# A change to a kernel

A Trainium2 kernel in raw Bass. Each change is traced through the code before it is run; then its result is given, and at the end why.

## The inputs

From the reference program:

~~~python
D_MODEL = 2048
BATCH = 1
SEQ = 512
DEPTH = 1
N_MIXERS = 4
N_SWA = (DEPTH + 3) // N_MIXERS
N_RWKV = (DEPTH + 2) // N_MIXERS
N_MLSTM = (DEPTH + 1) // N_MIXERS
N_FOX = DEPTH // N_MIXERS
SWA_HEAD_DIM = 64
SWA_HEADS = D_MODEL // SWA_HEAD_DIM
SWA_KV_HEADS = SWA_HEADS // 8
SWA_GROUP = SWA_HEADS // SWA_KV_HEADS
SWA_WIDTH = SWA_HEADS * SWA_HEAD_DIM
SWA_KV_WIDTH = SWA_KV_HEADS * SWA_HEAD_DIM
SWA_IN = 2 * SWA_WIDTH + 2 * SWA_KV_WIDTH
SWA_WINDOW = 128
SWA_BLOCK = 128
REL_BUCKETS = 32
REL_MAX_DIST = 128
RWKV_HEAD_DIM = 64
RWKV_HEADS = D_MODEL // RWKV_HEAD_DIM
RWKV_DECAY_LORA = 96
RWKV_AAA_LORA = 96
RWKV_N_MIX = 6
MLSTM_HEADS = 8
MLSTM_V_DIM = D_MODEL // MLSTM_HEADS
MLSTM_QK_DIM = MLSTM_V_DIM // 2
MLSTM_QK_WIDTH = MLSTM_HEADS * MLSTM_QK_DIM
MLSTM_V_WIDTH = MLSTM_HEADS * MLSTM_V_DIM
MLSTM_IN = 2 * MLSTM_QK_WIDTH + 3 * MLSTM_V_WIDTH + 2 * MLSTM_HEADS
MLSTM_CHUNK = 128
FOX_HEAD_DIM = 64
FOX_HEADS = D_MODEL // FOX_HEAD_DIM
FOX_BLOCK = 128
def setup_inputs(seed=0):
    out = dict(first_inputs(seed))
    for name, value in second_inputs(seed + 1).items():
        if name != "x":
            out[name + "_2"] = value
    return out
def setup_inputs(seed=0):
    import zlib
    import numpy as np
    out = dict(_drawn_inputs(seed))
    spreads = {}
    factors = {'swa_norm': 4.766,
     'swa_q_gain': 8.0,
     'swa_k_gain': 8.0,
     'swa_sinks': 8.0,
     'attn_norm_w_2': 4.489,
     'diff_subln_w_2': 7.967,
     'mla_q_norm_w_2': 8.0,
     'mla_kv_norm_w_2': 8.0,
     'final_norm_w_2': 2.865}
    for name, (base, spread) in spreads.items():
        noise = np.random.default_rng([zlib.crc32(name.encode()), seed]).standard_normal(out[name].shape)
        drawn = base * np.exp(spread * noise) if base else spread * noise
        out[name] = __import__('jax').numpy.asarray(drawn.astype(out[name].dtype))
    for name, factor in factors.items():
        out[name] = (out[name] * factor).astype(out[name].dtype)
    return out
~~~

## The kernel

This version passes the check below. Parts that the changes do not touch are left out, as marked.

~~~python
from contextlib import ExitStack
import math
import numpy as np
import concourse.bass as bass
from concourse import mybir
F32 = mybir.dt.float32
F32R = mybir.dt.float32r
ALU = mybir.AluOpType
ACT = mybir.ActivationFunctionType
AX = mybir.AxisListType
P = 128
D = 2048
S = 512
NT = S // P
KC = D // P
CW = 512
# ... lines 17 to 44 left out
ORDER = [0, 1, 2, 3, 8, 9, 10, 11, 12, 13, 14, 15, 4, 5, 6, 7]
H1 = {"out1": [8, 9, 10, 11, 12, 13, 14, 15], "out2": [8, 9, 10, 11, 4, 5, 6, 7]}
H2 = {"out1": [4, 5, 6, 7, 0, 1, 2, 3], "out2": [12, 13, 14, 15, 0, 1, 2, 3]}
NTH = {"out1": 0, "out2": 1}
# ... lines 49 to 83 left out
def build(nc, a, out):
    with ExitStack() as ctx:
# ... lines 86 to 98 left out
        def sem(name):
            return ctx.enter_context(nc.semaphore(name))
# ... lines 101 to 104 left out
        x_nat = over("x_nat", [P, NT, D], B_HI)
# ... lines 106 to 149 left out
        meta_nat = over("meta_nat", [META, D], SETA + 24576)
        meta_sq = over("meta_sq", [META, D], SETA + 57344)
# ... lines 152 to 206 left out
        ss_2, r_3 = sb("ss_2", [P, NT]), sb("r_3", [P, NT])
        sums_of = {"out1": over("sf_1", [P, 4, 4, HALF], MISC), "out2": over("sf_2", [P, 4, 4, HALF], MISC + 12416)}
        sx_hi = over("sx_hi", [P, 2, 8, HALF], SETA, F32R)
        sx_lo = over("sx_lo", [P, 2, 8, HALF], SETA + 16384, F32R)
        sy_hi = over("sy_hi", [P, 2, 8, HALF], SETA + 32768, F32R)
        sy_lo = over("sy_lo", [P, 2, 8, HALF], SETA + 49152, F32R)
        wl_hi = over("wl_hi", [P, 8, CW], SETA, F32R)
        wl_lo = over("wl_lo", [P, 8, CW], SETA + 16384, F32R)
        wl_raw = over("wl_raw", [P, 8, CW], SETA + 16384)
        we_hi = over("we_hi", [P, 4, CW], SETA + 32768, F32R)
        we_lo = over("we_lo", [P, 4, CW], SETA + 40960, F32R)
        h2_last = over("h2_last", [P, NT, CW], SETA + 49152)
        w_final = over("w_final", [P, D], SETA + 57344)
        ss_h = sb("ss_h", [P, NT, 3])
        turned_b = work
        c_p, c_d, c_w, c_22 = stage[:, 0:2], stage[:, 2:4], work[:, 0:2], work[:, 2:4]
        h2 = over("h2", [P, 3, NT, CW], MISC)
        acc = [ctx.enter_context(nc.psum_tensor(f"acc{t}", [P, CW], F32)) for t in range(NT)]
        sc2 = ctx.enter_context(nc.psum_tensor("sc2", [P, 2 * CW], F32))
        sc = [sc2[:, 0:CW], sc2[:, CW:2 * CW]]
        turn = [ctx.enter_context(nc.psum_tensor(f"turn{t}", [P, CW], F32)) for t in range(2)]
        o_ps = turn[1]
        x1_d = nc.dram_tensor("x1_d", (S, D), F32).ap()
        kv_d = nc.dram_tensor("kv_d", (KEYS, D), F32).ap()
        qa_d = nc.dram_tensor("qa_d", (S, HEADS * VD), F32).ap()
        qb_d = nc.dram_tensor("qb_d", (S, HEADS * QB), F32).ap()
        kvb_d = nc.dram_tensor("kvb_d", (KEYS, D), F32).ap()
        gate_d = nc.dram_tensor("gate_d", (S, CW), F32).ap()
        sum_d = {c: nc.dram_tensor(f"sum_{c}", (8, P, 4, CW), F32).ap() for c in NTH}
        row_d = nc.dram_tensor("row_d", (KVH * GROUP, SKEW + 1, BIAS_W), F32).ap()
        s_w0, s_gain_in = sem("s_w0"), sem("s_gain_in")
        s_raw = [sem(f"s_raw{i}") for i in range(2)]
        s_raw_2nd = [sem(f"s_raw_2nd{i}") for i in range(2)]
        s_hi, s_lo, s_used = sem("s_hi"), sem("s_lo"), sem("s_used")
        s_acc, s_evac = sem("s_acc"), sem("s_evac")
        s_turned, s_turn_hi, s_turn_lo = sem("s_turned"), sem("s_turn_hi"), sem("s_turn_lo")
        s_x = [sem(f"s_x_in{j}") for j in range(len(X_AT) - 1)]
        s_small, s_ident = sem("s_small"), sem("s_ident")
        s_half, s_rel = sem("s_half"), sem("s_rel")
        s_row_ps, s_row, s_row_d = sem("s_row_ps"), sem("s_row"), sem("s_row_d")
        s_bias = sem("s_bias")
        s_var, s_root = sem("s_var"), sem("s_root")
        ROOT_X, ROOT_K, ROOT_Q, ROOT_M, ROOT_2, ROOT_KV, ROOT_CQ, ROOT_O, ROOT_3 = 1, 2, 3, 11, 12, 13, 14, 15, 17
        s_d = sem("s_d")
        s_kn, s_qn, s_kdup = sem("s_kn"), sem("s_qn"), sem("s_kdup")
        s_qturn, s_qhi, s_qT = sem("s_qturn"), sem("s_qhi"), sem("s_qT")
        s_score, s_m, s_p = sem("s_score"), sem("s_m"), sem("s_p")
        s_tr, s_pT, s_pv, s_o = sem("s_tr"), sem("s_pT"), sem("s_pv"), sem("s_o")
        s_silu, s_og = sem("s_silu"), sem("s_og")
        s_xin, s_x1, s_x1d, s_x1back = sem("s_xin"), sem("s_x1"), sem("s_x1d"), sem("s_x1back")
        s_xr = [sem(f"s_xr{j}") for j in range(2)]
        s_x1sq = sem("s_x1sq")
        s_small2, s_out = sem("s_small2"), sem("s_out")
        s_meta_in, s_mturn, s_metaF, s_metaH, s_metaT = (sem("s_" + n) for n in ("meta_in", "mturn", "metaF", "metaH", "metaT"))
        s_meta, s_mtmp, s_mevac, s_mstage, s_mst = (sem("s_" + n) for n in ("meta", "mtmp", "mevac", "mstage", "mst"))
        s_kpe, s_kpe_ps, s_kpeT, s_ckvm = sem("s_kpe"), sem("s_kpe_ps"), sem("s_kpeT"), sem("s_ckvm")
        s_short = [sem(f"s_short{i}") for i in range(2)]
        s_st, s_gld, s_zero = sem("s_st"), sem("s_gld"), sem("s_zero")
        s_lam, s_alibi, s_fin_w, s_x1in, s_h2, s_fin = (sem("s_" + n) for n in ("lam", "alibi", "fin_w", "x1in", "h2", "fin"))
        s_qp_hi = sem("s_qp_hi")
        s_km_in, s_km_ps, s_km = sem("s_km_in"), sem("s_km_ps"), sem("s_km")
# ... lines 268 to 274 stand in the diff
        s_lastacc, s_p1, s_x1pair, s_comb = sem("s_lastacc"), sem("s_p1"), sem("s_x1pair"), sem("s_comb")
        class Attend:
            def __init__(self, kind):
                self.mla = kind == "mla"
                self.comps = 1 if self.mla else 2
                self.batches = 3 if self.mla else 2
                self.turn_after, self.values_after = (3, 5) if self.mla else (4, 6)
                self.ld_qk = [sem(f"s_{kind}_ld_qk{i}") for i in range(2)]
                self.ld_v = [sem(f"s_{kind}_ld_v{i}") for i in range(2)]
                (self.rope, self.full, self.free, self.score, self.m, self.p, self.w, self.pv, self.o, self.slope) = (
                    sem(f"s_{kind}_{n}") for n in ("rope", "full", "free", "score", "m", "p", "w", "pv", "o", "slope"))
        MLA, DIFF = Attend("mla"), Attend("diff")
        class Link:
            base, n = 0, 0
        link = Link()
        def after(eng, ins):
            link.n += 1
            ins.then_inc(s_d, 1)
            eng.wait_ge(s_d, link.base + link.n)
        x2 = a["x"]
        FIRST, SECOND = 32, 24
        PAIR = FIRST + SECOND
        SPLIT, SUMMED = 0, 1
        B, E, kind, number, raw_at, loads = {}, {}, [], [], [], []
        lows, raws, tiles = [0, 0], [0, 0], [0] * 8
        def load(which, n):
            slot = len(loads) % 2
            raws[slot] += 16 * (which == SPLIT)
            for i in range(n):
                kind.append(which)
                number.append(lows[which])
                tiles[4 * slot + i] += 16 * (which == SUMMED)
                raw_at.append((slot, i, raws[slot] if which == SPLIT else tiles[4 * slot + i]))
                lows[which] += 1
            loads.append((slot, which, lows[which]))
        for c in (*range(10), "out1", *range(12, 33), "out2", 35):
            B[c] = len(kind)
            if c in NTH:
                for q in range(PAIR // 4):
                    load(SUMMED, 4)
                continue
            E[c] = len(E)
            if c == 35:
                for n in range(EARLY_WL):
                    kind.append(None)
                    number.append(n)
                    raw_at.append(None)
            if c in range(19, 22):
                load(SPLIT, 4)
            elif c in range(22, 26):
                if c % 2 == 0:
                    load(SPLIT, 4)
                else:
                    B[c] -= 2
            else:
                for q in range((KC - EARLY_WL if c == 35 else KC) // 4):
                    load(SPLIT, 4)
        F_LAST = B[35]
        def free_slot(eng, g):
            if g >= 2:
# ... lines 335 to 337 left out
                else:
                    eng.wait_ge(s_wlo, n)
        def free_tile(eng, f):
            if kind[f - 8] == SPLIT:
                eng.wait_ge(s_lo, 8 + number[f - 8] + 1)
            else:
                eng.wait_ge(s_wlo, number[f - 8] + 1)
        def wait_low(eng, f):
            if kind[f] == SPLIT:
                eng.wait_ge(s_lo, 8 + number[f] + 1)
            elif kind[f] == SUMMED:
                eng.wait_ge(s_wlo, number[f] + 1)
            else:
                eng.wait_ge(s_lastlo, number[f] + 1)
        def w_at(f):
            n = f - F_LAST
            if n < 0 or EARLY_WL <= n < EARLY_WL + 4:
                return w_hi[:, f % 4], w_lo[:, f % 4]
            if n < EARLY_WL:
                return wl_hi[:, n], wl_lo[:, n]
            return we_hi[:, n - 12], we_lo[:, n - 12]
        def raw_of(f):
            if kind[f] is None:
                return wl_raw[:, number[f]]
            slot, i, _ = raw_at[f]
            return w_raw[:, slot, i]
        last_bank = [acc[2], acc[3], turn[0], turn[1]]
        def unit_time(u):
            return 12 + 3 * u
        def turn_time(A, head, b):
            if head == 0:
                return 6 + b
            return 12 * head + ((2, 5, 7)[b] if A.mla else (5, 8)[b])
        def score_at(A, u, comp):
            return CW - BANK_CUT if u % NT == NT - 1 else CW * (u % NT % 2 if A.mla else comp)
        def head_T(b, h):
            head = 2 * (b - 1) + h
            return (qT_a, qT_b)[head // 4][:, head % 4]
        block = ctx.enter_context(nc.Block())
        @block.sync
        def _(sp):
            w_in = a["swa_w_in"].rearrange("(q k p) c -> p q k c", p=P, k=4)
            w_out = a["swa_w_out"].rearrange("(q k p) c -> p q k c", p=P, k=4)
            w_out2 = a["w_out"].rearrange("(q k p) c -> p q k c", p=P, k=4)
            def small(dst, src):
                sp.dma_start(dst, src).then_inc(s_small, 16)
            group = [0]
            def next_slot():
                g = group[0]
                group[0] += 1
                free_slot(sp, g)
                return loads[g][0]
            def load_chunk(w, col, quads=(0, 1, 2, 3)):
                for rows in quads:
                    slot = next_slot()
                    sp.dma_start(w_raw[:, slot], w[:, rows, :, col:col + CW]).then_inc(s_raw[slot], 16)
            def load_pair(c, w):
                w_rows = w.rearrange("(k p) (c w) -> k p c w", p=P, w=CW)
                def load_tile(p, src):
                    slot, i, _ = raw_at[B[c] + p]
                    free_tile(sp, B[c] + p)
                    sp.dma_start(w_raw[:, slot, i], src).then_inc(s_tile[4 * slot + i], 16)
                group[0] += PAIR // 4
                for m in range(8):
                    load_tile(4 * m, w_rows[H1[c][m], :, 1])
                    if m == 0:
                        sp.wait_ge(s_sum2[c], 4 * 32)
                        sp.wait_ge(s_sum4[c], 4 * 16)
                    for j in range(3):
                        load_tile(4 * m + j + 1, sum_d[c][m, :, j])
                for m in range(8):
# ... lines 409 to 418 stand in the diff
            load_x(0)
            load_x(1)
            sp.dma_start(w_raw[:, next_slot(), 1:4], w_in[:, 0, 1:4, 2048:2048 + CW]).then_inc(s_raw[0], 16)
            load_x(2)
            load_x(3)
            load_chunk(w_in, 2048, quads=(1,))
            load_x(4)
            load_x(5)
            load_chunk(w_in, 2048, quads=(2, 3))
            small(rel[0:32, :], a["rel_bias"])
            small(marks[:], a["t5_marks"])
            small(sinks[:], a["swa_sinks"].partition_broadcast(P))
            small(gain_qk[:, 0], a["swa_q_gain"].partition_broadcast(P))
            small(gain_qk[:, 1], a["swa_k_gain"].partition_broadcast(P))
            for i in range(4):
                load_chunk(w_in, i * CW)
            for i in range(4):
                load_chunk(w_in, i * CW + 2560)
            small(gain_2[:], a["attn_norm_w"])
            load_chunk(w_out, 0)
            load_pair("out1", a["swa_w_out"])
            load_chunk(w_out, 3 * CW)
            for dst, name in ((gain_cq, "mla_q_norm_w"), (gain_ckv, "mla_kv_norm_w"), (cos, "cos"), (sin, "sin"),
                              (cos_m, "cos_m"), (sin_m, "sin_m"), (slopes, "slopes")):
                sp.dma_start(dst[:] if name not in ("cos", "sin") else dst[:].rearrange("p t d -> p (t d)"),
                             a[name]).then_inc(s_small2, 16)
            sp.dma_start(subln[:], a["diff_subln_w"].partition_broadcast(P)).then_inc(s_small2, 16)
            sp.wait_ge(s_row_d, 16)
            sp.dma_start(mask[:], a["mask"]).then_inc(s_small2, 16)
            w_in2 = a["w_in"].rearrange("(q k p) c -> p q k c", p=P, k=4)
            load_chunk(w_in2, 4608)
            load_chunk(w_in2, 4096)
            for i in range(4):
                load_chunk(w_in2, i * CW + 1024)
            w_uq = a["w_uq"].rearrange("(k p) c -> p k c", p=P)
            w_ukv = a["w_ukv"].rearrange("(k p) c -> p k c", p=P)
            for j in range(3):
                slot = next_slot()
                sp.dma_start(w_raw[:, slot], w_uq[:, :, j * CW:(j + 1) * CW]).then_inc(s_raw[slot], 16)
            for j in range(2):
                slot = next_slot()
                sp.dma_start(w_raw[:, slot, 0:2], w_ukv[:, :, 2 * j * CW:(2 * j + 1) * CW]).then_inc(s_raw[slot], 16)
                sp.dma_start(w_raw[:, slot, 2:4], w_ukv[:, :, (2 * j + 1) * CW:(2 * j + 2) * CW]).then_inc(s_raw_2nd[j], 16)
            for i in range(2):
                load_chunk(w_in2, i * CW)
            for i in range(2):
                load_chunk(w_in2, i * CW + 4928)
            for i in range(2):
                load_chunk(w_in2, i * CW + 3072)
            load_chunk(w_out2, 0, quads=[k // 4 for k in ORDER[::4]])
            load_pair("out2", a["w_out"])
            load_chunk(w_out2, 3 * CW, quads=[ORDER[n] // 4 for n in (8, 12)])
            for t in range(NT):
                rows = out[t * P:(t + 1) * P, :].rearrange("p (c w) -> p c w", c=4)
                first = 0 if t < NT - 1 else 2
                sp.wait_ge(s_fin, 2 * t + 1)
                sp.dma_start(rows[:, first:3], h2[:, first:3, t]).then_inc(s_out, 16)
                sp.wait_ge(s_fin, 2 * t + 2)
                sp.dma_start(rows[:, 3], h2_last[:, t]).then_inc(s_out, 16)
            sp.wait_ge(s_out, 16 * (2 * NT + 1))
        @block.tensor
        def _(pe):
# ... lines 481 to 623 left out
            def project_pair(c, straight):
# ... lines 625 to 644 left out
                for m in range(8):
                    for j in range(3):
                        p = FIRST + 3 * m + j
# ... lines 648 to 828 left out
                        pe.wait_ge(s_km, 1)
            ready_at, turned_at = {}, {}
            for i in range(2):
                attend_body(MLA, i, 26)
            pe.wait_ge(MLA.o, 2 * NU + 1)
            pe.wait_ge(s_km_in, 16)
            for h in range(HEADS):
                last = nc.tensor.transpose(turn[1][:, h * META:(h + 1) * META], diff_km[:, h * VD:(h + 1) * VD],
                                           ident[0:META, 0:META])
            last.then_inc(s_km_ps, 1)
            for i in range(2):
                attend_body(DIFF, i, 28)
            pe.wait_ge(DIFF.o, 2 * NU + 1)
            def gate_turn(b, f, og, src=stage):
                if f == 0:
                    pe.wait_ge(s_og, og)
                turn4(b + f, f % 2, [src[:, t, f * P:(f + 1) * P] for t in range(NT)])
            for k in range(KC):
                for t in range(NT):
                    project(30, k, t, setA_hi, setA_lo)
                if 5 <= k < 9:
                    gate_turn(54, k - 5, 5)
                if 9 <= k < 13:
                    gate_turn(58, k - 9, 6, gate_0)
            for k in range(KC):
                for t in range(NT):
                    project(31, k, t, setA_hi, setA_lo)
                if 9 <= k < 13:
                    gate_turn(62, k - 9, 7)
            pe.wait_ge(s_turn_lo, 66 + EARLY)
            for k in range(KC):
                if 7 <= k < 11:
                    gate_turn(66, k - 7, 8)
                if k >= 12:
                    pe.wait_ge(s_turn_lo, 66 + (k - 12) + 1 + EARLY)
                for t in range(NT):
                    project(32, k, t, setB_hi, setB_lo, kc=ORDER[k])
            project_pair("out2", 32)
            def project_last(n, t):
                rows, bank = slice(t * P, (t + 1) * P), last_bank[t]
                if n == 0:
                    if t < 2:
                        pe.wait_ge(s_dif, 2 + t + 1)
                    else:
                        pe.wait_ge(s_comb, 8 + t - 1)
                if t == 0:
                    wait_low(pe, F_LAST + n)
                wh, wl = w_at(F_LAST + n)
                mm(bank[:], setB_hi[:, ORDER[n], rows], wh, start=(n == 0), stop=False)
                mm(bank[:], setB_hi[:, ORDER[n], rows], wl, start=False, stop=False)
                last = mm(bank[:], setB_lo[:, ORDER[n], rows], wh, start=False, stop=(n == KC - 1))
                if n == KC - 1:
                    last.then_inc(s_lastacc, 1)
            for n in range(KC):
                for t in range(2):
                    project_last(n, t)
            for t in range(2, NT):
                for n in range(KC):
                    project_last(n, t)
        @block.scalar
# ... lines 889 to 895 stand in the diff
                    if kind[f] == SUMMED:
                        act.wait_ge(s_tile[4 * slot + i], target)
                    elif i == 0:
                        act.wait_ge(s_raw[slot], target)
                    done = s_hi if kind[f] == SPLIT else s_whi
                if f in (B[22], B[24]):
                    act.wait_ge(s_raw_2nd[(f - B[22]) // 4], 16)
                if f < F_LAST:
                    act.wait_ge(s_used, f + 1)
                elif f >= F_LAST + EARLY_WL:
                    act.wait_ge(s_used, f - EARLY_WL + 1 if f < F_LAST + 12 else F_LAST + 4)
                nc.scalar.activation(w_at(f)[0], raw_of(f), ACT.Copy).then_inc(done, 1)
            def split_hi(c, k):
                make_hi(B[c] + k + AHEAD)
            def evacuate(c, scale, end=None, cols=CW, dst=stage):
                end = B[c] + KC if end is None else end
                for n, t in enumerate((2, 3, 0, 1) if c == 12 else range(NT)):
                    if n < NT - 1:
                        act.wait_ge(s_acc, 3 * E[c] + n + 1)
                    else:
                        act.wait_ge(s_used, end + 4)
                    nc.scalar.activation(dst[:, t, 0:cols], acc[t][:, 0:cols], ACT.Copy,
                                         scale=scale[:, t:t + 1] if scale is not None else 1.0).then_inc(s_evac, 1)
            def evacuate_meta(m, cols=CW):
                act.wait_ge(s_meta, m + 1)
                nc.scalar.activation(tmp_m[:, 0:cols], sc[0][32:32 + META, 0:cols], ACT.Copy).then_inc(s_mtmp, 1)
            def stored(chunk):
                act.wait_ge(s_short[chunk % 2], 16 * ((chunk - 18) // 2 + 1))
            def store(c, dst, col, m=None, src=stage, signal=s_st):
                cols = slice(col, col + CW)
                act.wait_ge(s_evac, 4 * E[c] + 8)
                act.dma_start(dst[0:S, :].rearrange("(t p) c -> p t c", p=P)[:, :, cols], src[:]).then_inc(signal, 16)
                if m is not None:
                    cols = slice(col, col + CW)
                    act.wait_ge(s_mstage, m + 1)
                    act.dma_start(dst[S:KEYS, cols], stage_m[:]).then_inc(s_mst, 16)
            def turn_hi(b, bank, dst, gain):
                act.wait_ge(s_turned, b + 1)
                nc.scalar.activation(dst, turn[bank][:], ACT.Copy, scale=gain).then_inc(s_turn_hi, 1)
            act.dma_start(w_raw[:, 0, 0], a["swa_w_in"][0:P, 2048:2048 + CW]).then_inc(s_w0, 16)
            act.dma_start(gain_in[:], a["swa_norm"]).then_inc(s_gain_in, 16)
            act.sem_inc(s_evac, 4)
            act.sem_inc(MLA.free, 1)
            act.sem_inc(DIFF.free, 1)
            act.wait_ge(s_ident, 2)
            nc.scalar.activation(warmed[:], ident[:, 0:1], ACT.Copy)
            act.wait_ge(s_w0, 16)
            nc.scalar.activation(w_hi[:, 0], w_raw[:, 0, 0], ACT.Copy).then_inc(s_hi, 1)
            act.wait_ge(s_gain_in, 16)
            turn_hi(0, 0, setA_hi[:, 0], gain_in[:, 0:1])
            act.wait_ge(s_raw[0], 16)
            for f in range(1, AHEAD):
                nc.scalar.activation(w_hi[:, f], w_raw[:, 0, f], ACT.Copy).then_inc(s_hi, 1)
            for k in range(KC):
                if k + 1 < KC:
                    turn_hi(k + 1, (k + 1) % 2, setA_hi[:, k + 1], gain_in[:, k + 1:k + 2])
                split_hi(0, k)
            act.wait_ge(s_root, ROOT_X)
            evacuate(0, r_x)
            act.wait_ge(s_row_ps, 1)
# ... lines 956 to 1038 left out
            def keep_p1(c):
                for i in range(2):
                    if i == 0:
                        act.wait_ge(s_prod, 7 * NTH[c] + 1)
                    else:
                        act.wait_ge(s_used, B[c] + FIRST - 4 + 5)
# ... lines 1045 to 1059 left out
            for p in range(AHEAD + 1, PAIR + AHEAD):
# ... lines 1061 to 1065 left out
                if FIRST <= p < PAIR and (p - FIRST) % 3 == 0:
                    load_xr((p - FIRST) // 12, (p - FIRST) // 3 % 4)
                if p == FIRST:
# ... lines 1069 to 1071 left out
                if p == FIRST + 20:
# ... lines 1073 to 1235 left out
            act.wait_ge(DIFF.pv, 2 * NU + EARLY)
            act.dma_start(gate_0[:], gate_d.rearrange("(t p) c -> p t c", p=P)).then_inc(s_gld, 16)
            for k in range(KC):
                split_hi(30, k)
                if k == 0:
                    act.wait_ge(s_evac, 4 * E[29] + 8)
                    gate_sigmoid2()
                if k == 2:
                    act.wait_ge(s_gld, 16)
                    act.wait_ge(s_og, 5)
                    gate_sigmoid2(gate_0)
                if 5 <= k < 9:
                    turn_hi(54 + k - 5, (k - 5) % 2, setB_hi[:, 12 + k - 5], 1.0)
                if 9 <= k < 13:
                    turn_hi(58 + k - 9, (k - 9) % 2, setB_hi[:, 8 + k - 9], 1.0)
            evacuate(30, r_2)
            for k in range(KC):
                split_hi(31, k)
                if k == 0:
                    act.wait_ge(s_evac, 4 * E[30] + 8)
                    act.wait_ge(s_sf, 3)
                    gate_sigmoid2()
                if 9 <= k < 13:
                    turn_hi(62 + k - 9, (k - 9) % 2, setB_hi[:, k - 9], 1.0)
            evacuate(31, r_2)
            def load_x1(c):
                cols = slice(c * CW, (c + 1) * CW)
                act.dma_start(h2[:, c], x1_d.rearrange("(t p) c -> p t c", p=P)[:, :, cols]).then_inc(s_x1in, 16)
            def load_x1_tile(c, t):
                cols, tiles = slice(c * CW, (c + 1) * CW), slice(t, t + 1)
                act.dma_start(h2[:, c, tiles], x1_d.rearrange("(t p) c -> p t c", p=P)[:, tiles, cols]).then_inc(s_x1pair, 16)
            def square(n, src, total, junk=None):
                if n >= 12:
                    act.wait_ge(s_sq, n - NT + 1)
                nc.scalar.activation(x_in[:, n % NT] if junk is None else junk, src, ACT.Square, accum_out=total).then_inc(s_sq, 1)
            for k in range(KC):
                split_hi(32, k)
                if k == 0:
                    act.wait_ge(s_evac, 4 * E[31] + 8)
                    gate_sigmoid2()
                if k == 1:
                    act.wait_ge(s_used, B[32] + 4)
                    split_s("out2", 0)
                if 7 <= k < 11:
                    turn_hi(66 + k - 7, (k - 7) % 2, setB_hi[:, 4 + k - 7], 1.0)
                if k == 8:
                    load_x1(0)
                if k == 11:
                    split_s("out2", 1)
            begin_pair("out2", 32)
            for p in range(AHEAD + 1, FIRST):
                make_hi(B["out2"] + p)
                if 6 <= p < 30 and p % 3 == 0:
                    act.wait_ge(s_s, 8)
                    load_x1_tile(1 + (p - 6) // 12, (p - 6) // 3 % 4)
                if p == 23:
                    act.wait_ge(s_h2, 1)
                    for t in range(NT):
                        square(t, h2[:, 0, t], ss_h[:, t, 0:1])
            for p in range(FIRST, FIRST + SECOND):
# ... lines 1296 to 1303 stand in the diff
                make_hi(F_LAST + n)
                if n == EARLY_WL:
                    act.wait_ge(s_used, F_LAST + 4)
                    act.dma_start(w_final[:], a["final_norm_w"].partition_broadcast(P)).then_inc(s_fin_w, 16)
                    act.dma_start(h2_last[:], x1_d.rearrange("(t p) c -> p t c", p=P)[:, :, 3 * CW:D]).then_inc(s_x1last, 16)
            for c in range(1, 3):
                act.wait_ge(s_h2, c + 1)
                for t in range(NT):
                    square(4 * c + t, h2[:, c, t], ss_h[:, t, c:c + 1], (stage, work)[c - 1][:, t])
            for t in range(NT):
                act.wait_ge(s_sum, t + 1)
                square(12 + t, h2_last[:, t], ss_c[:, t:t + 1])
            act.wait_ge(s_root, ROOT_3 + NT - 1)
            last = NT - 1
            nc.scalar.activation(h2[:, 0:2, last], h2[:, 0:2, last], ACT.Copy, scale=r_3[:, last:NT]).then_inc(s_fin_last, 1)
            act.wait_ge(s_fin_last, 1)
            act.dma_start(out[last * P:S, :].rearrange("p (c w) -> p c w", c=4)[:, 0:2], h2[:, 0:2, last]).then_inc(s_out, 16)
        @block.gpsimd
        def _(pool):
            def make_lo(f):
                if kind[f] == SPLIT:
                    pool.wait_ge(s_hi, number[f] + 1)
                    hi, lo = w_at(f)
                    nc.gpsimd.tensor_tensor(lo, raw_of(f), hi.bitcast(F32), ALU.subtract).then_inc(s_lo, 1)
            def split_lo(c, k):
                make_lo(B[c] + k + AHEAD)
            def root(dst, src, n, count, rows=P):
                pool.wait_ge(s_var, count)
                nc.gpsimd.tensor_tensor(dst, src, half[0:rows, 0:n], ALU.pow).then_inc(s_root, 1)
            def block_sums(c, i, k):
                rows, w, d = slice(2 * i, 2 * i + 2), a["swa_w_out" if c == "out1" else "w_out"], sum_d[c]
                top, low = (w[h[2 * i] * P:(h[2 * i] + 2) * P].rearrange("(m p) (c w) -> m p c w", p=P, w=CW) for h in (H1[c], H2[c]))
                if k in (0, 1, 2, 3):
                    src = (low[:, :, 2], top[:, :, 1], low[:, :, 1], top[:, :, 2])[k]
                    pool.dma_start(d[rows, :, k], src).then_inc(s_block[c], 16)
                elif k == 7:
                    pool.wait_ge(s_block[c], 64 * (i + 1))
                    pool.dma_start(d[rows, :, 1], top[:, :, 2], accum_op=ALU.add).then_inc(s_sum2[c], 16)
                elif k == 8:
                    pool.dma_start(d[rows, :, 3], low[:, :, 2], accum_op=ALU.add).then_inc(s_sum2[c], 16)
                elif k == 11:
                    pool.wait_ge(s_sum2[c], 32 * (i + 1))
                    pool.dma_start(d[rows, :, 0], d[rows, :, 1], accum_op=ALU.add).then_inc(s_sum3[c], 16)
                elif k == 14:
                    pool.wait_ge(s_sum3[c], 16 * (i + 1))
                    pool.dma_start(d[rows, :, 2], d[rows, :, 0], accum_op=ALU.add).then_inc(s_sum4[c], 16)
            pool.sem_inc(s_lo, 8)
            nc.gpsimd.memset(ident[:], 0.0).then_inc(s_ident, 1)
            nc.gpsimd.memset(half[:], -0.5).then_inc(s_half, 1)
            pool.wait_ge(s_ident, 1)
            nc.gpsimd.affine_select(out=ident[:], in_=ident[:], compare_op=ALU.not_equal, fill=1.0, base=0,
                                    pattern=[[-1, P]], channel_multiplier=1).then_inc(s_ident, 1)
            for f in range(AHEAD):
                pool.wait_ge(s_hi, f + 1)
                nc.gpsimd.tensor_tensor(w_lo[:, f], w_raw[:, 0, f], w_hi[:, f].bitcast(F32), ALU.subtract).then_inc(s_lo, 1)
            for k in range(KC):
                split_lo(0, k)
            pool.wait_ge(s_half, 1)
            root(r_x[:], ss_x[:], NT, ROOT_X)
            for k in range(KC):
# ... lines 1364 to 1389 left out
            for c in (13, 14, 15):
                for k in range(KC):
# ... lines 1392 to 1398 left out
                    if c == 15:
                        block_sums("out2", 0, k)
            for i in range(3):
                for k in range(KC):
                    split_lo(16 + i, k)
                    block_sums("out2", i + 1, k)
# ... lines 1405 to 1496 left out
        def _(dve):
# ... lines 1498 to 1522 left out
            V.tensor_scalar(ss_x[:], ss_x[:], 1.0 / D, EPS, ALU.mult, ALU.add).then_inc(s_var, 1)
# ... lines 1524 to 1644 left out
            def group_lo(c, p):
                f = B[c] + p
                dve.wait_ge(s_whi, number[f] + 1)
                hi, lo = w_at(f)
                V.tensor_tensor(lo, raw_of(f), hi.bitcast(F32), ALU.subtract).then_inc(s_wlo, 1)
# ... lines 1650 to 1654 left out
            def begin_second(c):
                n = 2 * NTH[c]
                group_lo(c, FIRST)
                for i in range(2):
                    product_done(c, 2, i, FIRST - 3)
                    dve.wait_ge(s_p1, n + i + 1)
                    V.tensor_tensor(c_d[:, i], sc[i], c_p[:, i], ALU.subtract).then_inc(s_v, 1)
                group_lo(c, FIRST + 1)
                group_lo(c, FIRST + 2)
                for i in range(2):
                    dve.wait_ge(s_v, n + i + 1)
                    product_done(c, 3, i, FIRST - 2)
                    V.tensor_tensor(c_w[:, i], acc[i][:], c_d[:, i], ALU.add).then_inc(s_w, 1)
                group_lo(c, FIRST + 3)
                dve.wait_ge(s_w, n + 2)
                for i in range(2):
                    product_done(c, 4, i, FIRST - 1)
                    V.tensor_tensor(c_d[:, i], acc[2 + i][:], c_d[:, i], ALU.subtract).then_inc(s_dif, 1)
            def end_second(c):
                dve.wait_ge(s_dif, 2 * NTH[c] + 2)
                for i in range(2):
                    product_done(c, 5, i, FIRST + 21)
                    V.tensor_tensor(c_p[:, i], turn[i][:], c_p[:, i], ALU.add).then_inc(s_comb, 1)
                for i in range(2):
                    product_done(c, 6, i, FIRST + 22)
                    V.tensor_tensor(c_22[:, i], sc[i], c_w[:, i], ALU.add).then_inc(s_comb, 1)
                dve.wait_ge(s_comb, 8 * NTH[c] + 4)
                for i in range(2):
                    product_done(c, 7, i, FIRST + 23)
# ... lines 1684 to 1706 left out
            for p in range(FIRST + 4, PAIR):
# ... lines 1708 to 1714 left out
            V.tensor_scalar(ss_m[:], ss_m[:], 1.0 / D, EPS, ALU.mult, ALU.add).then_inc(s_var, 1)
# ... lines 1716 to 1735 left out
            V.tensor_scalar(ss_1[:], ss_1[:], 1.0 / D, EPS, ALU.mult, ALU.add).then_inc(s_var, 1)
# ... lines 1737 to 1838 left out
                            rotate((x1, x2_), (x1, x2_), cos[:], sin[:], [rope_t[:, n] for n in range(4)]).then_inc(MLA.rope, 1)
                            dve.wait_ge(MLA.rope, i * 4 + (head + 1))
                        if A.mla and Q == turn_time(A, head, 1):
                            dve.wait_ge(s_qp_hi, i * 4 + (head + 1))
                            V.scalar_tensor_tensor(qpT[0:ROPE, head % 2], turn[0][ROPE:P, :], B_SCALE,
                                                   qpT[ROPE:P, head % 2].bitcast(F32), ALU.mult, ALU.subtract).then_inc(MLA.free, 1)
                    for u in range(NU):
                        for comp in range(A.comps):
                            if Q == unit_time(u) + comp:
                                soften2(A, i, u, comp)
            for A, body in ((MLA, 4 + NU), (DIFF, 2 * NU)):
                first = link.n
                for i in range(2):
                    link.base, link.n = i * body + first, 0
                    attend_body(A, i)
                    assert link.n == body, (link.n, body)
                link.base, link.n = 0, first + 2 * body
            def sub_square(c):
                after(dve, V.tensor_tensor(o_sq[:], o_nat[:, c], o_nat[:, c], ALU.mult))
                after(dve, V.tensor_reduce(ss_o.rearrange("p (t h) -> p t h", t=NT),
                                           o_sq[:].rearrange("p t (h d) -> p t h d", d=VD), AX.X, ALU.add))
                V.tensor_scalar(ss_o, ss_o, 1.0 / VD, EPS, ALU.mult, ALU.add).then_inc(s_var, 1)
            def sub_scale(c, root):
                o = o_nat[:, c].rearrange("p t (h d) -> p t h d", d=VD)
                dve.wait_ge(s_root, root)
                for t in range(NT):
                    last = V.tensor_tensor(o[:, t], o[:, t], r_o[:, 4 * t:4 * t + 4].unsqueeze(2).to_broadcast([P, 4, VD]), ALU.mult)
                after(dve, last)
                for t in range(NT):
                    last = V.tensor_tensor(o[:, t], o[:, t], subln[:].unsqueeze(1).to_broadcast([P, 4, VD]), ALU.mult)
                after(dve, last)
            gate(4, o_nat[:, 3])
            gate(5, o_nat[:, 2], gate_0)
            gated_lo(54, 12)
            gated_lo_sums("out2", 58, 8, 12)
            sub_square(0)
            sub_scale(0, ROOT_O)
            sub_square(1)
            gate(6, o_nat[:, 0])
            gated_lo(62, 0)
            sub_scale(1, ROOT_O + 1)
            gate(7, o_nat[:, 1])
            split_s_lo("out2", 0)
            gated_lo_sums("out2", 66, 4, 0)
            split_s_lo("out2", 1)
            def last_lo(n):
                dve.wait_ge(s_lasthi, n + 1)
                V.tensor_tensor(wl_lo[:, n], wl_raw[:, n], wl_hi[:, n].bitcast(F32), ALU.subtract).then_inc(s_lastlo, 1)
            for m in range(8):
                for j in range(4):
                    group_lo("out2", 4 * m + j)
                if m == 3:
                    dve.wait_ge(s_evac, 4 * E[32] + 8)
                    dve.wait_ge(s_x1in, 16)
                    V.tensor_tensor(h2[:, 0], h2[:, 0], stage[:], ALU.add).then_inc(s_h2, 1)
                    dve.wait_ge(s_h2, 1)
            dve.wait_ge(s_sq, 4)
            begin_second("out2")
            group_lo("out2", FIRST + 4)
            group_lo("out2", FIRST + 5)
# ... lines 1899 to 1907 stand in the diff
                V.tensor_tensor(h2[:, j + 1], h2[:, j + 1], (stage, work)[j][:], ALU.add).then_inc(s_h2, 1)
            dve.wait_ge(s_fin_w, 16)
            dve.wait_ge(s_h2, 3)
            dve.wait_ge(s_sq, 12)
            for c in range(3):
                last = V.tensor_tensor(h2[:, c], h2[:, c], w_final[:, c * CW:(c + 1) * CW].unsqueeze(1).to_broadcast([P, NT, CW]), ALU.mult)
            after(dve, last)
            after(dve, V.tensor_reduce(ss_2[:], ss_h[:], AX.X, ALU.add))
            dve.wait_ge(s_x1last, 16)
            after(dve, V.tensor_scalar(ss_2[:], ss_2[:], 1.0 / D, EPS, ALU.mult, ALU.add))
            for t in range(NT):
                dve.wait_ge(s_lastacc, t + 1)
                V.tensor_tensor(h2_last[:, t], last_bank[t][:], h2_last[:, t], ALU.add).then_inc(s_sum, 1)
                dve.wait_ge(s_sq, 12 + t + 1)
                V.scalar_tensor_tensor(ss_2[:, t:t + 1], ss_c[:, t:t + 1], 1.0 / D, ss_2[:, t:t + 1], ALU.mult, ALU.add).then_inc(s_var, 1)
                dve.wait_ge(s_root, ROOT_3 + t)
                first = 0 if t < NT - 1 else 2
                V.tensor_scalar(h2[:, first:3, t], h2[:, first:3, t], r_3[:, t:t + 1], None, ALU.mult).then_inc(s_fin, 1)
                V.scalar_tensor_tensor(h2_last[:, t], h2_last[:, t], r_3[:, t:t + 1], w_final[:, 3 * CW:D],
                                       ALU.mult, ALU.mult).then_inc(s_fin, 1)
_BY_PARTITION = ["swa_norm", "attn_norm_w", "mla_q_norm_w", "mla_kv_norm_w"]
_INS = ["x", "rel_bias", "swa_norm", "swa_w_in", "swa_q_gain", "swa_k_gain", "swa_sinks", "swa_w_out", "meta_tokens_2",
        "attn_norm_w_2", "w_in_2", "diff_lambda_2", "diff_subln_w_2", "mla_q_norm_w_2", "w_uq_2", "mla_kv_norm_w_2",
        "w_ukv_2", "w_out_2", "final_norm_w_2"]
def kernel(**inputs):
    import numpy as _np
    import concourse.bacc as _bacc
    from concourse import mybir as _mybir
    from concourse.bass_utils import run_bass_kernel_spmd as _run
    nc = _bacc.Bacc("TRN2", target_bir_lowering=False, num_devices=1)
    arrays, args = {}, {}
    def give(name, v):
        arrays[f"in_{name}"] = v
        args[name] = nc.dram_tensor(f"in_{name}", v.shape, _mybir.dt.float32, kind="ExternalInput").ap()
    for name in _INS:
        v = _np.ascontiguousarray(inputs[name])
        name = name.removesuffix("_2")
        v = v[0] if v.shape[0] == 1 else v
        give(name, _np.ascontiguousarray(v.reshape(-1, P).T) if name in _BY_PARTITION else v)
    give("t5_marks", t5_onehot())
    for name, v in zip(("cos", "cos_m", "sin", "sin_m"), rotations()):
        give(name, v)
    give("mask", causal_mask())
    give("alibi", alibi_distance())
    give("slopes", _np.tile(_np.exp2(-8.0 * _np.arange(1, HEADS + 1) / HEADS).astype(_np.float32), (P, 1)))
    out = nc.dram_tensor("out0", (S, D), _mybir.dt.float32, kind="ExternalOutput").ap()
    build(nc, args, out)
    r = _run(nc, [arrays], core_ids=[0])
    return r.results[0]["out0"].reshape(1, S, D)
~~~

## The check

Each version is built for the chip and then run in the instruction-level simulator with its race detector on. The run must end, and the outputs must be finite and agree with the reference within bounds. A version can fail by a data race, a semaphore race, a deadlock, NaN or inf, wrong values, a read of memory that it has not written, or a refusal by the build. The simulator fills memory that was never written with NaN and refuses most reads of bytes that still belong to an earlier tile.

## Change 1, to the kernel above

~~~diff
--- before.py
+++ after.py
@@ -268,7 +268,7 @@
         s_sum, s_sq, s_fin_last, s_x1last = sem("s_sum"), sem("s_sq"), sem("s_fin_last"), sem("s_x1last")
         s_sf, s_shi, s_s = sem("s_sf"), sem("s_shi"), sem("s_s")
         s_tile = [sem(f"s_tile{i}") for i in range(8)]
-        s_whi, s_wlo, s_wl = sem("s_whi"), sem("s_wlo"), sem("s_wl")
+        s_whi, s_wlo, s_wl = sem("s_whi"), sem("s_wlo"), [sem(f"s_wl{q}") for q in range(4)]
         s_block, s_sum2, s_sum3, s_sum4 = ({c: sem(f"s_{n}_{c}") for c in NTH} for n in ("block", "sum2", "sum3", "sum4"))
         s_lasthi, s_lastlo = sem("s_lasthi"), sem("s_lastlo")
         s_prod, s_v, s_w, s_dif = sem("s_prod"), sem("s_v"), sem("s_w"), sem("s_dif")
@@ -409,10 +409,10 @@
                     load_tile(FIRST + 3 * m, w_rows[H2[c][m], :, 1])
                     load_tile(FIRST + 3 * m + 1, sum_d[c][m, :, 3])
                     load_tile(FIRST + 3 * m + 2, w_rows[H2[c][m], :, 2])
-                    if c == "out2" and m in (2, 4):
-                        q = 2 * (m - 2)
+                    if c == "out2" and m >= 4:
+                        q = 2 * (m - 4)
                         sp.wait_ge(s_used, B[c] + FIRST + 4)
-                        sp.dma_start(wl_raw[:, q:q + 4], w_out2[:, ORDER[q] // 4, :, 3 * CW:D]).then_inc(s_wl, 16)
+                        sp.dma_start(wl_raw[:, q:q + 2], w_out2[:, ORDER[q] // 4, q % 4:q % 4 + 2, 3 * CW:D]).then_inc(s_wl[m - 4], 16)
             def load_x(j):
                 cols = slice(X_AT[j], X_AT[j + 1])
                 sp.dma_start(x_nat[:, :, cols], x2.rearrange("(t p) c -> p t c", p=P)[:, :, cols]).then_inc(s_x[j], 16)
@@ -889,7 +889,7 @@
         def _(act):
             def make_hi(f):
                 if kind[f] is None:
-                    act.wait_ge(s_wl, 16 * (number[f] // 4 + 1))
+                    act.wait_ge(s_wl[number[f] // 2], 16)
                     done = s_lasthi
                 else:
                     slot, i, target = raw_at[f]
@@ -1296,8 +1296,8 @@
                 make_hi(B["out2"] + p)
                 if p == FIRST:
                     keep_p1("out2")
-                if (p - FIRST) % 3 == 2 and 3 <= (p - FIRST) // 3 < 7:
-                    n = 2 * ((p - FIRST) // 3 - 3)
+                if (p - FIRST) % 3 == 2 and 4 <= (p - FIRST) // 3 < 8:
+                    n = 2 * ((p - FIRST) // 3 - 4)
                     make_hi(F_LAST + n)
                     make_hi(F_LAST + n + 1)
             for n in range(EARLY_WL, KC):
@@ -1899,9 +1899,9 @@
             for m in range(2, 8):
                 for j in range(3):
                     group_lo("out2", FIRST + 3 * m + j)
-                if 3 <= m < 7:
-                    last_lo(2 * m - 6)
-                    last_lo(2 * m - 5)
+                if 4 <= m < 8:
+                    last_lo(2 * m - 8)
+                    last_lo(2 * m - 7)
             end_second("out2")
             dve.wait_ge(s_x1pair, 128)
             for j in range(2):
~~~

### Trace

1. The diff, hunk by hunk.
 - Semaphores: `s_wl` changes from one semaphore to a list of four.
 - SP `load_pair`: two DMAs of four tiles at m = 2 and 4 become four DMAs of two tiles at m = 4..7, into `wl_raw[:, q:q + 2]`, each on `s_wl[m - 4]`.
 - ACT `make_hi`: the wait becomes `s_wl[number[f] // 2] >= 16`.
 - ACT loop: the pair of early `make_hi(F_LAST + n)` calls moves from triples 3..6 to triples 4..7.
 - DVE loop: `last_lo` pairs move from m = 3..6 to m = 4..7.

2. Indices. The old code covered tiles 0..7 with `last_lo(2*m-6)` and q = 0, 4, so `EARLY_WL` is 8; this agrees with `wl_hi` being [P, 8, CW] and with the last chunk loading quads for n = 8 and 12. New SP trips:
 - m=4: q=0, `ORDER[0] // 4` = 0, rows 0:2, model tiles 0 and 1, tiles `wl_raw` 0 and 1.
 - m=5: q=2, `ORDER[2] // 4` = 0, rows 2:4, model tiles 2 and 3.
 - m=6: q=4, `ORDER[4]` = 8, quad 2, rows 0:2, tiles 8 and 9.
 - m=7: q=6, `ORDER[6]` = 10, quad 2, rows 2:4, tiles 10 and 11.
 PE reads `setB_hi[:, ORDER[n], rows]` with `wl` tile n, so n=4 pairs with k=8 and n=6 with k=10. The order matches. Both DMA sides are [128, 2, 512] fp32.

3. Do the waits match the increments? Tiles n = 0..7 give `number // 2` = 0,0,1,1,2,2,3,3. Each list member receives exactly one DMA of 16 and is waited at 16 twice. Since only the full 16 of one DMA can meet the wait, no other DMA's engine completions can fill it. The Trainium skill's DMA page warns about two DMAs in flight sharing one semaphore; here each transfer has its own.

4. Names and number of semaphores. The printed users of `s_wl` are the SP increment and the ACT wait, both converted. Omitted regions cannot be read for another use. Counting the printed declarations: about 120 outside `Attend` when `s_x` holds six, plus 2 x 14 from `Attend`, is about 148; three more give about 151. The chip has 256, and the reservations of builder and runtime are not stated, so a refusal for lack of semaphores is not shown.

5. Does the DMA overwrite live bytes? `wl_raw` sits at SETA+16384, 8 x 2048 = 16384 bytes, up to SETA+32768, over `sx_lo`. The DMA is preceded by `sp.wait_ge(s_used, B[c] + FIRST + 4)`. `s_used` carries an offset of 4, as `evacuate` waits `end + 4` for all tiles before `end`. The threshold therefore means all 32 first-half tiles are consumed. The threshold is unchanged and the issue is later, so every access ordered before the old DMA is ordered before the new one. `sy_hi` starts at SETA+32768, just past it.

6. ACT writes `wl_hi`, SETA..SETA+16384, over `sx_hi`. The first write now comes after `make_hi(B["out2"] + FIRST + 14)`, which waits `s_used >= f + 1` = B+FIRST+15. That exceeds B+FIRST+4, and the `s_wl[0]` wait also follows the SP wait. PE reads of `sx_hi` in the first half are closed by either.

7. `wl_lo` and `wl_raw` are the same bytes. `last_lo(n)` reads `wl_raw[:, n]`, subtracts `wl_hi[:, n]` and writes in place after `s_lasthi >= n + 1`. ACT has then finished reading tile n. Could a later DMA hit a tile already turned into low part? DMA m=5 writes tiles 2 and 3 while DVE may write 0 and 1; the footprints are disjoint, and each tile is loaded once.

8. Order of `s_lasthi` on ACT. At p = FIRST+14, (14 % 3 == 2, 14 // 3 == 4), n = 0: tiles 0, 1. p = FIRST+17: tiles 2, 3. p = FIRST+20: tiles 4, 5. p = FIRST+23: 23 // 3 = 7, n = 6: tiles 6, 7. The loop `range(FIRST, FIRST + SECOND)` ends at FIRST+23, so the last pair is reached. Then `for n in range(EARLY_WL, KC)` starts at 8. The eight tiles are complete and in order.

9. DVE: m=4 gives `last_lo(0)`, `(1)`; m=5 gives 2, 3; m=6 gives 4, 5; m=7 gives 6, 7. All precede `end_second`. `s_lastlo` reaches 8 and PE's `wait_low` for n=7 asks for 8.

10. Can the new positions form a cycle? First trip: SP at m=4 issues tiles FIRST+12..14, which need the low parts of FIRST+4..6 through `free_tile`, then the `s_wl[0]` DMA. DVE produced those low parts before its m=4 body. ACT makes the high part of FIRST+14, then waits `s_wl[0]`; DVE does the low parts of FIRST+12..14, then waits `s_lasthi` 1 and 2. ACT's high part of FIRST+14 needs PE past tile FIRST+10, whose low part is also earlier. Nothing points forward.

11. Middle and last trips. SP m=5 needs low parts FIRST+7..9, and m=6 needs FIRST+10..12; all precede DVE's `last_lo(0)`. SP m=7 needs FIRST+13..15. FIRST+15 comes after `last_lo(1)`, which depends on `s_wl[0]`, issued by SP at m=4. The `s_wl[3]` DMA follows, and ACT waits for it after the high part of FIRST+23. PE needs the low part of FIRST+15, which follows `last_lo(1)`; ACT gave that after FIRST+14, so it does not need PE further on.

12. After the pair: SP's two `load_chunk` groups wait for low parts of groups two back, the last pair tiles being FIRST+16..19 and FIRST+20..23. DVE reaches these without `s_raw` of the new groups. ACT at n=8 waits `s_raw`, after all `s_lasthi` increments. `end_second` waits on PE products, which need only pair tiles. PE's `project_last` n=0 needs `s_dif` 3, given in `begin_second`, and `s_lastlo` 1. No cycle.

13. Later users of SETA: `we_hi` at SETA+32768 is written after `s_used >= F_LAST + 4`; `w_final` and `h2_last` likewise. These lines are untouched, and none overlaps `wl`.

14. Weighing. No fault is found. The riskiest new access is the final `wl_raw[:, 6:8]` DMA at m=7, late in SP's queue and consumed at p = FIRST+23. Its overwrite is closed by `sp.wait_ge(s_used, B[c] + FIRST + 4)` and its read by `act.wait_ge(s_wl[number[f] // 2], 16)`. The remaining risk is an unseen semaphore or omitted line. The forecast is that this version should pass.

Verdict before the run: it passes the check (chance of passing: 93 in 100).

### Result

The version passed the check. It also gave the right result on a Trainium2 chip.

## Why change 1 passed

A near version failed with a semaphore race:

~~~text
SemaphoreRace: Activation (I-13103) waits for semaphore $201 s_wl >= 16, which can be met by SP (I-612) (incremented it to 16) and also by SP (I-628) (incremented it to 48): on hardware the wait may pass after either.
~~~

From that version to this one:

~~~diff
--- before.py
+++ after.py
@@ -269,5 +269,5 @@
         s_sf, s_shi, s_s = sem("s_sf"), sem("s_shi"), sem("s_s")
         s_tile = [sem(f"s_tile{i}") for i in range(8)]
-        s_whi, s_wlo, s_wl = sem("s_whi"), sem("s_wlo"), sem("s_wl")
+        s_whi, s_wlo, s_wl = sem("s_whi"), sem("s_wlo"), [sem(f"s_wl{q}") for q in range(4)]
         s_block, s_sum2, s_sum3, s_sum4 = ({c: sem(f"s_{n}_{c}") for c in NTH} for n in ("block", "sum2", "sum3", "sum4"))
         s_lasthi, s_lastlo = sem("s_lasthi"), sem("s_lastlo")
@@ -413,5 +413,5 @@
                         q = 2 * (m - 4)
                         sp.wait_ge(s_used, B[c] + FIRST + 4)
-                        sp.dma_start(wl_raw[:, q:q + 2], w_out2[:, ORDER[q] // 4, q % 4:q % 4 + 2, 3 * CW:D]).then_inc(s_wl, 16)
+                        sp.dma_start(wl_raw[:, q:q + 2], w_out2[:, ORDER[q] // 4, q % 4:q % 4 + 2, 3 * CW:D]).then_inc(s_wl[m - 4], 16)
             def load_x(j):
                 cols = slice(X_AT[j], X_AT[j + 1])
@@ -890,5 +890,5 @@
             def make_hi(f):
                 if kind[f] is None:
-                    act.wait_ge(s_wl, 16 * (number[f] // 2 + 1))
+                    act.wait_ge(s_wl[number[f] // 2], 16)
                     done = s_lasthi
                 else:
~~~

The weak point was completion counting for the four `wl_raw` transfers. SP issues them at m = 4..7. Each sits behind the same threshold, `sp.wait_ge(s_used, B[c] + FIRST + 4)`, and none waits for the one before it, so several can be in flight together.

In the near version all four incremented one `s_wl`, and ACT waited `16 * (number[f] // 2 + 1)`. For tiles 0 and 1 that is 16. The message says `s_wl >= 16` could be met by I-612 or by I-628, which took it to 48. By that count I-628 is likely the m = 6 transfer. ACT could then have read `wl_raw[:, 0:2]` before those bytes landed.

Here `s_wl[m - 4]` gives each transfer its own semaphore, and `act.wait_ge(s_wl[number[f] // 2], 16)` pairs tiles 0..7 with members 0,0,1,1,2,2,3,3. Only that transfer's full 16 can meet the wait. The deciding rule is in the Trainium skill's DMA page, and the message agrees: where a wait counts only some of the transfers in flight on one semaphore, another DMA's engine completions can fill the count; one semaphore per in-flight transfer avoids this.

The kernel before the change also put two transfers on one `s_wl` and passed. The printed lines order its second transfer neither after ACT's first wait nor after the first transfer's increments, so what protected it is unclear.

The trace in hindsight. The forecast was right, and step 3 decided it: each list member gets one DMA of 16, so "no other DMA's engine completions can fill it".

Recounted: 120 semaphores outside `Attend` plus 28 make 148, then 151. ACT's pairs fall at FIRST+14, +17, +20 and +23. SP's loads at m = 7 need the low parts of FIRST+13..15.

Step 4 rested on unprinted reservations and on unseen uses of `s_wl`. Steps 5 and 6 rested on left-out `project_pair` lines for which half reads `sx_hi` and `sx_lo`, and step 12 partly on left-out `free_slot` lines. The pass settles the semaphore budget and the absence of a stale `s_wl` user, and the chip run also ended with the right result.

To carry over. When a load is split into more DMAs that can be in flight together, a safe form is that each wait counts in full a semaphore only its own transfer increments, or that every increment the wait does not count is ordered after the wait or after the increments it counts; check too that the index from tile to semaphore matches on the issuing and the waiting side.
